# A change to a kernel

A Trainium2 kernel in Tile for eight cores. Each change is traced through the code before it is run; then its result is given, and at the end why.

## The inputs

From the reference program:

~~~python
D_MODEL = 1024
BATCH = 1
SEQ = 1024
DEPTH = 1
N_META = 16
BLK = 128
WINDOW = 128
ROPE_THETA = 10000.0
EPS = 1e-6
NEG_INF = -1e30
SWA_HQ = 8
SWA_HKV = 2
SWA_G = SWA_HQ // SWA_HKV
SWA_DH = 64
DIFF_H = 8
DIFF_DQ = 32
DIFF_DV = 2 * DIFF_DQ
IN_WIDTHS = (SWA_HQ * SWA_DH, SWA_HKV * SWA_DH, SWA_HKV * SWA_DH,
             DIFF_H * 2 * DIFF_DQ, DIFF_H * 2 * DIFF_DQ, DIFF_H * DIFF_DV)
IN_WIDTH = 2304
MIX_WIDTH = SWA_HQ * SWA_DH + DIFF_H * DIFF_DV
N_EXPERTS = 32
TOP_K = 4
D_FF = D_MODEL
SWIGLU_LIMIT = 7.0
SWIGLU_ALPHA = 1.702
MOE_BLK = 128
kernel_name = "hymba_swa_sink_diffattn_gptoss_moe"
_drawn_inputs = setup_float32
def setup_float32(seed: int = 0) -> dict:
    key = jax.random.key(0)
    ks = jax.random.split(key, 24)
    f32 = jnp.float32
    def nrm(k, shape, s):
        return jax.random.normal(k, shape, f32) * s
    def gain(k, shape):
        return 1.0 + 0.05 * jax.random.normal(k, shape, f32)
    return {
        "x": nrm(ks[0], (BATCH, SEQ, D_MODEL), 1.0),
        "meta_tokens": nrm(ks[1], (N_META, D_MODEL), 1.0),
        "g_attn": gain(ks[2], (DEPTH, D_MODEL)),
        "w_in": nrm(ks[3], (DEPTH, D_MODEL, IN_WIDTH), D_MODEL ** -0.5),
        "g_q_swa": gain(ks[4], (DEPTH, SWA_DH)),
        "g_k_swa": gain(ks[5], (DEPTH, SWA_DH)),
        "g_q_diff": gain(ks[6], (DEPTH, DIFF_DQ)),
        "g_k_diff": gain(ks[7], (DEPTH, DIFF_DQ)),
        "sink_swa": nrm(ks[8], (DEPTH, SWA_HQ), 0.5),
        "lambda_q1": nrm(ks[9], (DEPTH, DIFF_DQ), 0.1),
        "lambda_k1": nrm(ks[10], (DEPTH, DIFF_DQ), 0.1),
        "lambda_q2": nrm(ks[11], (DEPTH, DIFF_DQ), 0.1),
        "lambda_k2": nrm(ks[12], (DEPTH, DIFF_DQ), 0.1),
        "g_diff_head": gain(ks[13], (DEPTH, DIFF_DV)),
        "w_out": nrm(ks[14], (DEPTH, MIX_WIDTH, D_MODEL), MIX_WIDTH ** -0.5),
        "g_ffn": gain(ks[15], (DEPTH, D_MODEL)),
        "w_router": nrm(ks[16], (DEPTH, D_MODEL, N_EXPERTS), D_MODEL ** -0.5),
        "b_router": nrm(ks[17], (DEPTH, N_EXPERTS), 0.01),
        "w_mlp1": nrm(ks[18], (DEPTH, N_EXPERTS, D_MODEL, 2 * D_FF), D_MODEL ** -0.5),
        "b_mlp1": nrm(ks[19], (DEPTH, N_EXPERTS, 2 * D_FF), 0.02),
        "w_mlp2": nrm(ks[20], (DEPTH, N_EXPERTS, D_FF, D_MODEL), D_FF ** -0.5),
        "b_mlp2": nrm(ks[21], (DEPTH, N_EXPERTS, D_MODEL), 0.02),
    }
def setup_float32(seed=0):
    import zlib
    import numpy as np
    out = dict(_drawn_inputs(seed))
    spreads = {}
    factors = {'g_q_swa': 5.522,
     'g_k_swa': 3.717,
     'sink_swa': 8.0,
     'lambda_q2': 3.492,
     'b_mlp1': 5.73,
     'b_mlp2': 6.584}
    for name, (base, spread) in spreads.items():
        noise = np.random.default_rng([zlib.crc32(name.encode()), seed]).standard_normal(out[name].shape)
        drawn = base * np.exp(spread * noise) if base else spread * noise
        out[name] = __import__('jax').numpy.asarray(drawn.astype(out[name].dtype))
    for name, factor in factors.items():
        out[name] = (out[name] * factor).astype(out[name].dtype)
    return out
def setup_inputs():
    return {k: jnp.asarray(v).astype(jnp.bfloat16) for k, v in setup_float32(0).items()}
~~~

## The kernel

This version passes the check below. Parts that the changes do not touch are left out, as marked.

~~~python
import math
import numpy as np
import ml_dtypes
import concourse.bass as bass
from concourse import mybir
F32 = mybir.dt.float32
F16 = mybir.dt.float16
BF16 = mybir.dt.bfloat16
I32 = mybir.dt.int32
U32 = mybir.dt.uint32
OP = mybir.AluOpType
ACTF = mybir.ActivationFunctionType
AX = mybir.AxisListType.X
EPS = 1e-6
T = 1024
D = 1024
W = 256
# ... lines 18 to 35 left out
def kernel(tc, ins, outs):
    nc = tc.nc
    A = lambda k: ins[k][:]
    x = ins["x"][0]
    meta = ins["meta_tokens"][:, :]
    w_in = ins["w_in"][0]
    w_out = ins["w_out"][0]
    ident = np.eye(128, dtype=np.float32)
    ii, jj = np.meshgrid(np.arange(128), np.arange(128), indexing="ij")
    c_bf = np.concatenate(
        [ident, np.where(jj >= ii, 0.0, -1e30), np.where(jj <= ii, 0.0, -1e30)], axis=1
    ).astype(ml_dtypes.bfloat16)
    c_16 = np.concatenate(
        [ident, (ii < jj).astype(np.float32), np.broadcast_to(np.arange(128, dtype=np.float32), (128, 128)),
# ... lines 50 to 62 stand in the diff
    tokid = (np.arange(8)[None, None, :] * 128 + np.arange(128)[:, None, None] + np.zeros((1, 4, 1))).reshape(128, 32)
    c_32 = np.concatenate(
        [np.broadcast_to(reset.reshape(1, 32), (128, 32)), tokid,
         1024.0 + np.arange(128)[:, None], np.full((128, 64), -0.5), np.broadcast_to(np.arange(32.0), (128, 32)),
         1024.0 + np.arange(128)[:, None] + 128.0 * (np.arange(8)[None, :] % 2),
         np.broadcast_to(keyc, (128, 64)), np.eye(128, 32)],
        axis=1,
    ).astype(np.float32)
    d_rope = nc.inline_tensor(_rope_tables(), name="c_rope")
# ... lines 72 to 78 stand in the diff
    gated = nc.dram_tensor("gated", [1, 64], F16)
    pid = nc.sync.partition_id()
    per = tc.alloc_tile_pool(name="per", bufs=1)
    wps = [tc.alloc_tile_pool(name="wp0", bufs=1, side="right")]
    def ptile(shape, dt, name):
        return per.tile(shape, dt, name=name)
# ... lines 85 to 91 stand in the diff
    creset, ctok, cdump = c32[:, 0:32], c32[:, 32:64], c32[:, 64:65]
    cmh, ciota, cdump8 = c32[:, 65:129], c32[:, 129:161], c32[:, 161:169]
    ckey, cid32 = c32[:, 169:233], c32[:, 233:265]
    ctok16 = ptile([128, 32], F16, "ctok16")
    vecT = ptile([128, 8], F32, "vecT")
    x_own = ptile([128, D], BF16, "x_own")
    wo = ptile([128, 8, D], BF16, "wo")
    h_sb = ptile([128, D], F32, "h_sb")
    wr = ptile([128, 8, 32], BF16, "wr")
    br = ptile([1, 32], BF16, "br")
    gffn = ptile([128, D], BF16, "gffn")
    mixT = ptile([128, 8, 128], F16, "mixT")
    mixR = ptile([128, 8, 128], F16, "mixR")
    atp = tc.alloc_tile_pool(name="atp", bufs=1)
    ap1 = tc.alloc_tile_pool(name="ap1", bufs=1)
    ap2 = tc.alloc_tile_pool(name="ap2", bufs=2)
    psA = tc.alloc_tile_pool(name="psA", bufs=1, space=bass.MemoryType.PSUM)
    class Queue:
        last = None
        def dma_start(self, **kw):
            if self.last is None:
                r = nc.sync.dma_start(**kw)
            else:
                with tc.issue_after(self.last):
                    r = nc.sync.dma_start(**kw)
            self.last = r.ins
            return r
    sy = Queue()
    sy.dma_start(out=x_own[:], in_=x[bass.ds(pid * 128, 128), :])
    sy.dma_start(out=cbf[:], in_=d_bf[:, :])
    vrow = ap1.tile([8, 128], BF16, name="vrow")
    sy.dma_start(out=vrow[:], in_=A("g_attn").rearrange("o (t p) -> (o t) p", p=128))
    wcol = ap1.tile([128, 8, 2304], BF16, name="wcol")
    def load_cols(c0, n):
        sy.dma_start(out=wcol[:, :, c0:c0 + n], in_=w_in[:, c0:c0 + n].rearrange("(t p) f -> p t f", p=128))
    load_cols(0, 768)
    rope = ap1.tile([128, 2, 48], F32, name="rope")
    sy.dma_start(out=rope[:].rearrange("p a b -> p (a b)"), in_=d_rope[bass.ds(pid * 128, 128), :])
    ropem = ap1.tile([48, 2, 48], F32, name="ropem")
    sy.dma_start(out=ropem[:].rearrange("p a b -> p (a b)"), in_=d_rope[1024:1072, :])
    grow = ap1.tile([128, 192], BF16, name="grow")
    for dst, k, n in ((0, "g_q_diff", 32), (32, "g_q_swa", 64), (96, "g_k_diff", 32), (128, "g_k_swa", 64)):
        sy.dma_start(out=grow[:, dst:dst + n], in_=ins[k][0].partition_broadcast(128))
    xm = ap1.tile([48, D], BF16, name="xm")
    nc.gpsimd.memset(xm[:], 0.0)
    sy.dma_start(out=xm[0:16, :], in_=meta)
    sy.dma_start(out=xm[32:48, :], in_=meta)
    load_cols(768, 512)
    load_cols(1280, 512)
    sy.dma_start(out=c16[:], in_=d_16[:, :])
    load_cols(1792, 512)
    kv = pid // 4
    wm = ap1.tile([128, 8, 256], BF16, name="wm")
    for dst, off in ((0, pid * 64 + 1280), (64, kv * 64 + 512), (128, pid * 64 + 1792), (192, kv * 64 + 640)):
        sy.dma_start(out=wm[:, :, dst:dst + 64], in_=w_in[:, bass.ds(off, 64)].rearrange("(t p) f -> p t f", p=128))
    lamb = ap1.tile([128, 4, 32], BF16, name="lamb")
    for i, k in enumerate(("lambda_q1", "lambda_k1", "lambda_q2", "lambda_k2")):
        sy.dma_start(out=lamb[:, i, :], in_=ins[k][0].partition_broadcast(128))
    gdh = ap1.tile([128, 1], BF16, name="gdh")
    nc.gpsimd.memset(gdh[:], 1.0)
    sy.dma_start(out=gdh[64:128, :], in_=ins["g_diff_head"][0].unsqueeze(1))
    ghs = ap1.tile([128, 1], F32, name="ghs")
    nc.gpsimd.memset(ghs[:], 1.0)
    nc.gpsimd.memset(ghs[64:128, :], 1.0 - (0.8 - 0.6 * math.exp(-0.3 * 0)))
    sinkb = ap1.tile([128, 1], BF16, name="sinkb")
    sy.dma_start(out=sinkb[:], in_=ins["sink_swa"][0].partition_broadcast(128))
    sy.dma_start(out=c32[:], in_=d_32[:, :])
    sy.dma_start(out=cown[:], in_=d_own[bass.ds(pid * 128, 128), :])
    def load_bias(ev):
        brow = wps[0].tile([24, 128], BF16, name="brow", bufs=2)
        sy.dma_start(out=brow[0:16, :], in_=ins["b_mlp1"][0, bass.ds(ev, 1), :].rearrange("e (t p) -> (e t) p", p=128))
        sy.dma_start(out=brow[16:24, :], in_=ins["b_mlp2"][0, bass.ds(ev, 1), :].rearrange("e (t p) -> (e t) p", p=128))
        return brow
    def load_w1(b, ev):
        w1 = wps[b].tile([128, 8, 2048], BF16, name="w1")
        for q in range(4):
            sy.dma_start(out=w1[:, 2 * q:2 * q + 2, :],
                         in_=ins["w_mlp1"][0, bass.ds(ev, 1), q * 256:(q + 1) * 256, :].rearrange("e (t p) f -> p (e t) f", p=128))
        return w1
    def load_w2(b, ev):
        w2 = wps[b].tile([128, 8, 1024], BF16, name="w2")
        for q in range(2):
            sy.dma_start(out=w2[:, 4 * q:4 * q + 4, :],
                         in_=ins["w_mlp2"][0, bass.ds(ev, 1), q * 512:(q + 1) * 512, :].rearrange("e (t p) f -> p (e t) f", p=128))
        return w2
    send = atp.tile([128, 8, 386], F16, name="send")
    recv = atp.tile([128, 8, 386], F16, name="recv")
    QT = atp.tile([128, 1024], F16, name="QT")
    KZ = atp.tile([128, 3, 1024], F16, name="KZ")
    KM = atp.tile([128, 48], F16, name="KM")
    KaM = atp.tile([128, 16], F16, name="KaM")
    vm = atp.tile([48, 129], F16, name="vm")
    zt = per.tile([128, D], F16, name="zt")
# ... lines 185 to 195 left out
    def x_terms(xt, n, col, tag):
# ... lines 197 to 207 left out
        sx2 = ap1.tile([128, 3], F32, name=f"sx{tag}")
        nc.vector.tensor_scalar(sx2[:n, 0:1], ssx[:n, col:col + 1], EPS / D, EPS * EPS, OP.mult, OP.add)
        nc.vector.tensor_scalar(sx2[:n, 1:2], ssx[:n, col:col + 1], 1.0 / D, EPS, OP.mult, OP.add)
        nc.scalar.activation(sx2[:n, 1:2], sx2[:n, 1:2], ACTF.Sqrt)
        nc.vector.reciprocal(sx2[:n, 2:3], sx2[:n, 1:2])
        return hi, lo, sx2
    xh, xl, sxx = x_terms(x_own, 128, 0, "o")
    def tables(rp, n, tag):
        tcs = ap1.tile([n, 2, 192], F32, name=f"tcs{tag}")
        for base in (0, 96):
            for off, fo, hf in ((0, 0, 16), (32, 16, 32)):
                b = base + off
                g = grow[:n, b:b + 2 * hf].rearrange("p (b d) -> p b d", d=hf)
                nc.gpsimd.tensor_tensor(tcs[:, 0, b:b + 2 * hf].rearrange("p (b d) -> p b d", d=hf), g,
# ... lines 222 to 228 stand in the diff
        eng = nc.gpsimd if n == 128 else nc.vector
        sq = ap2.tile([128, 512], F32, name="sq")[:].rearrange("p (h d) -> p h d", d=hd)
        nc.scalar.activation(sq[:n, :nh], src, ACTF.Square)
        ss = ap2.tile([128, 16], F32, name="ss")
# ... lines 233 to 246 stand in the diff
        pp = psA.tile([128, 512], F32, name="pp", tag="g", bufs=3)
        ops = [(t, dt) for t in terms for dt in range(8)]
        for i, (t, dt) in enumerate(ops):
            nc.tensor.matmul(pp[:, 0:n], t[:, dt, :], wcol[:, dt, c0:c0 + n], start=i == 0, stop=i == len(ops) - 1)
        return pp
    p_qa = proj(0, 512, (xh, xl))
    norm_rope(p_qa[:].rearrange("p (h d) -> p h d", d=64), 128, 8, 64, sxx, tcs_o, 32,
              lambda t1, t2: nc.vector.tensor_tensor(send[:, :, 64:128], t1[:, :8], t2[:, :8], OP.add))
    p_ka = proj(512, 256, (xh, xl))
    def put_ka(t1, t2):
        b4 = lambda t: _bc(t[:, 0:2, :].unsqueeze(2), [128, 2, 4, 64])
        nc.vector.tensor_tensor(send[:, :, 192:256].rearrange("p (k r) d -> p k r d", r=4), b4(t1), b4(t2), OP.add)
    norm_rope(p_ka[:, 0:128].rearrange("p (h d) -> p h d", d=64), 128, 2, 64, sxx, tcs_o, 128, put_ka)
    nc.scalar.activation(send[:, :, 321:385].rearrange("p (k r) d -> p k r d", r=4),
# ... lines 261 to 268 left out
    norm_rope(p_kd[:].rearrange("p (h d) -> p h d", d=32), 128, 16, 32, sxx, tcs_o, 96,
              lambda t1, t2: nc.vector.tensor_tensor(o2v(128), h2(t1), h2(t2), OP.add))
    p_vd = proj(1792, 512, (xh,))
    nc.scalar.activation(send[:, :, 256:320], p_vd[:].rearrange("p (h d) -> p h d", d=64), ACTF.Copy, scale=sxx[:, 2:3])
    with tc.collective(replica_groups=GROUP, shared_outs=[recv[:]], sems=1) as cc:
        cc.remote_dma_broadcast_einops(recv[:], send[:], remote_sem=cc.sems[0], rearrange="R p S f -> S p R f")
        cc.wait_inc(cc.sems[0], 16, acquire=[recv[:]])
    mh, ml, sxm = x_terms(xm, 48, 1, "m")
    pm = psA.tile([48, 256], F32, name="pm", tag="m")
    for i, (t, dt) in enumerate([(t, dt) for t in (mh, ml) for dt in range(8)]):
        nc.tensor.matmul(pm[:], t[:, dt, :], wm[:, dt, :], start=i == 0, stop=i == 15)
    kmt = ap1.tile([48, 128], F16, name="kmt")
    norm_rope(pm[:, 0:64].rearrange("p (h d) -> p h d", d=32), 48, 2, 32, sxm, tcs_m, 96,
              lambda t1, t2: nc.vector.tensor_tensor(kmt[:, 0:64].rearrange("p (h d) -> p h d", d=32),
                                                     t1[:48, 0:2], t2[:48, 0:2], OP.add))
    norm_rope(pm[:, 64:128].rearrange("p (h d) -> p h d", d=64), 48, 1, 64, sxm, tcs_m, 128,
# ... lines 285 to 296 stand in the diff
    nc.vector.tensor_tensor(lprod[:], lv[:, :, 0, :], lv[:, :, 1, :], OP.mult)
# ... lines 298 to 304 stand in the diff
    nc.vector.tensor_scalar(nlam[:], nlam[:], -lam_init, None, OP.add)
    nc.vector.tensor_scalar(gvec[:], gdh[:], ghs[:, 0:1], None, OP.mult)
    sinkf = atp.tile([128, 2], F32, name="sinkf")
    nc.vector.tensor_copy(sinkf[:, 0:1], sinkb[:])
    nc.vector.tensor_scalar(sinkf[:, 1:2], sinkb[:], -1.0, None, OP.mult)
    def gate(src, col):
        sy.dma_start(out=gated[0:1, col:col + 8], in_=src)
    gate(recv[0:1, 0, 0:8], 0)
    for half in range(2):
        sy.dma_start(out=wo[half * 64:(half + 1) * 64],
                     in_=w_out[half * 512:(half + 1) * 512, :].rearrange("(r d) f -> d r f", d=64))
    sy.dma_start(out=wr[:], in_=ins["w_router"][0].rearrange("(t p) e -> p t e", p=128))
# ... lines 317 to 322 stand in the diff
    wps.append(tc.alloc_tile_pool(name="wp1", bufs=1, side="right"))
    ap1 = tc.alloc_tile_pool(name="ap1b", bufs=1)
    ap2 = tc.alloc_tile_pool(name="ap2b", bufs=2)
    psA = tc.alloc_tile_pool(name="psA2", bufs=1, space=bass.MemoryType.PSUM)
    nc.gpsimd.tensor_copy(ctok16[:], ctok)
    mixed = atp.tile([128, 8, 128], F16, name="mixed")
    negM = atp.tile([128, 8], F32, name="negM")
    rsum = ap1.tile([128, 8], F32, name="rsum")
    esink = ap1.tile([128, 8], F32, name="esink")
    for half in range(2):
        js = slice(half * 512, half * 512 + 512)
        tq = psA.tile([128, 4, 128], F16, name="tq", tag="o", bufs=2)
        tk = psA.tile([128, 4, 128], F16, name="tk", tag="st"[half])
        for r in range(4):
            nc.tensor.transpose(tk[:, r, :], recv[:, half * 4 + r, 128:256], id16)
        for r in range(4):
            nc.tensor.transpose(tq[:, r, :], recv[:, half * 4 + r, 0:128], id16)
        nc.vector.tensor_copy(KZ[0:32, 0, js], tk[0:32].rearrange("p r t -> p (r t)"))
        nc.scalar.copy(KZ[32:64, 1, js], tk[32:64].rearrange("p r t -> p (r t)"))
        nc.scalar.copy(QT[:, js], tq[:].rearrange("p r t -> p (r t)"))
        nc.vector.tensor_copy(KZ[64:128, 2, js], tk[64:128].rearrange("p r t -> p (r t)"))
    def swa(j):
# ... lines 345 to 360 left out
        nc.scalar.activation(P[:, 0:nk + 16], s_ps[:, 0:nk + 16], ACTF.Exp, bias=negM[:, j:j + 1], scale=0.125,
                             accum_out=rsum[:, j:j + 1])
# ... lines 363 to 371 left out
        for b in range(nb):
            nc.tensor.matmul(o_ps[:], PTs[:, b, :], recv[:, lo + b, 321:385], start=b == 0, stop=False)
        nc.tensor.matmul(o_ps[:], PTs[0:16, 3, :], vm[0:16, 65:129], start=False, stop=True)
        den = ap2.tile([128, 1], F32, name="den")
        nc.vector.tensor_tensor(den[:], esink[:, j:j + 1], rsum[:, j:j + 1], OP.add)
        nc.vector.reciprocal(den[:], den[:])
        nc.vector.tensor_scalar(mixed[:, j, 0:64], o_ps[:], den[:], None, OP.mult)
    for c in range(2):
        qs = slice(c * 512, (c + 1) * 512)
        PT = ap2.tile([128, 8, 2, 512], F16, name="PT")
        ov = [psA.tile([128, 4, 65], F32, name="o2", tag="o", bufs=2) for part in range(2)]
        def pv(kt):
            for part in range(2):
                for qt in range(4):
                    nc.tensor.matmul(ov[part][:, qt, :], PT[:, kt, part, qt * 128:(qt + 1) * 128], recv[:, kt, 256:321],
                                     start=False, stop=kt == 7, skip_group_check=True)
# ... lines 388 to 399 stand in the diff
                        nc.tensor.matmul(ov[part][:, qt, :], PTm[part * 32:part * 32 + 16, qt * 128:(qt + 1) * 128],
                                         vm[part * 32:part * 32 + 16, 0:65], start=qt == 0, stop=False,
                                         skip_group_check=True)
            else:
                pv(kt - 1)
# ... lines 405 to 410 stand in the diff
        nc.vector.tensor_scalar(rc[:, 1, :], rc[:, 1, :], nlam[:], None, OP.mult)
        od = ap2.tile([128, 2, 4, 64], F32, name="od")
        for part in range(2):
            nc.vector.tensor_tensor(od[:, part], ov[part][:, :, 0:64], _bc(rc[:, part, :].unsqueeze(2), [128, 4, 64]), OP.mult)
        nc.vector.tensor_tensor(od[:, 0], od[:, 0], od[:, 1], OP.add)
        nc.vector.tensor_tensor(od[:, 1], od[:, 0], od[:, 0], OP.mult)
        vs = ap2.tile([128, 4], F32, name="vs")
        nc.vector.tensor_reduce(vs[:], od[:, 1], axis=AX, op=OP.add)
# ... lines 419 to 424 stand in the diff
            nc.tensor.transpose(mt[:, qt, :], mixed[:, c * 4 + qt, :], id16)
        nc.vector.tensor_scalar(mixT[:, c * 4:c * 4 + 4, :], mt[:], gvec[:], None, OP.mult)
    with tc.collective(replica_groups=GROUP, shared_outs=[mixR[:]], sems=1) as cc:
        cc.remote_dma_broadcast_einops(mixR[:], mixT[:], remote_sem=cc.sems[0], rearrange="R p S f -> S p R f")
        cc.wait_inc(cc.sems[0], 16, acquire=[mixR[:]])
    psA.release()
# ... lines 431 to 446 stand in the diff
    for hf in range(2):
        nc.tensor.matmul(mps[hf][:], idb, x_own[:, hf * 512:(hf + 1) * 512], start=True, stop=False)
    for hf in range(2):
        for r in range(8):
            nc.tensor.matmul(mps[hf][:], mixR[:, r, :], wo[:, r, hf * 512:(hf + 1) * 512], start=False, stop=r == 7)
        nc.scalar.activation(junk2[:], mps[hf][:], ACTF.Square, accum_out=ssh[:, hf:hf + 1])
    nc.vector.tensor_tensor(ssh[:, 2:3], ssh[:, 0:1], ssh[:, 1:2], OP.add)
    nc.vector.tensor_scalar(ssh[:, 2:3], ssh[:, 2:3], 1.0 / D, EPS, OP.mult, OP.add)
    nc.gpsimd.tensor_tensor(ssh[:, 3:4], ssh[:, 2:3], cmh[:, 0:1], OP.pow)
    vtp = psM.tile([128, 8, 128], F16, name="vtp", tag="xp")
    vT = bp1.tile([128, 8, 128], F16, name="vT")
    for hf in range(2):
        cs = slice(hf * 512, (hf + 1) * 512)
        nc.vector.scalar_tensor_tensor(v16[:, cs], mps[hf][:], ssh[:, 3:4], gffn[:, cs], OP.mult, OP.mult)
        for dt in range(hf * 4, hf * 4 + 4):
            nc.tensor.transpose(vtp[:, dt, :], v16[:, dt * 128:(dt + 1) * 128], id16)
        nc.scalar.copy(vT[:, hf * 4:hf * 4 + 4, :], vtp[:, hf * 4:hf * 4 + 4, :])
    lgp = yps[0][:, 0:32]
# ... lines 465 to 472 stand in the diff
        lg = bp1.tile([128, 32], F32, name="lg")
        nc.vector.tensor_copy(lg[:], lgp)
        top = bp1.tile([128, 8], F32, name="top")
        tix = bp1.tile([128, 8], U32, name="tix")
# ... lines 477 to 480 left out
        nc.scalar.activation(ex[:], lg[:], ACTF.Exp, bias=ntop[:])
# ... lines 482 to 484 left out
        nc.vector.tensor_tensor(sel[:], _bc(ciota.unsqueeze(1), [128, 4, 32]), _bc(tixf[:].unsqueeze(2), [128, 4, 32]), OP.is_equal)
        selm = bp1.tile([128, 32], F32, name="selm")
        nc.vector.tensor_reduce(selm[:], sel[:].rearrange("p k e -> p e k"), axis=AX, op=OP.add)
        gs = bp1.tile([128, 1], F32, name="gs")
        nc.vector.scalar_tensor_tensor(ex[:], ex[:], 1.0, selm[:], OP.mult, OP.mult, accum_out=gs[:])
        nc.vector.reciprocal(gs[:], gs[:])
        gate_t = bp1.tile([128, 32], F32, name="gate_t")
        nc.vector.tensor_scalar(gate_t[:], ex[:], gs[:], None, OP.mult)
# ... lines 493 to 498 stand in the diff
    gidx = bp1.tile([128, 4, 8], U32, name="gidx")
# ... lines 500 to 505 stand in the diff
        nc.vector.tensor_reduce(Gsel[:, k, :], gm[:], axis=AX, op=OP.add)
    def slots(k0, K):
        n = K * 8
        col = 64 + k0 * 16
        gflat = Gsel[:, k0:k0 + K, :].rearrange("p e r -> p (e r)")
        m16 = bp1.tile([128, n], F16, name=f"m16_{k0}")
        nc.vector.tensor_scalar(m16[:], gflat, 0.0, None, OP.is_gt)
        cp1, cp0 = yps[0][:, col:col + n], yps[0][:, col + n:col + 2 * n]
        nc.tensor.matmul(cp1, ones16, m16[:], start=True, stop=True)
        nc.tensor.matmul(cp0, tri16, m16[:], start=True, stop=True)
        big = bp1.tile([128, n], F32, name=f"big{k0}")
        nc.vector.tensor_scalar(big[:], m16[:], -4096.0, 4096.0, OP.mult, OP.add)
        G16 = bp1.tile([128, n], F16, name=f"G16_{k0}")
# ... lines 519 to 537 left out
        for i in range(K):
            k = k0 + i
            Am = bp1.tile([128, 8, 128], F16, name="Am", tag="Am", bufs=2)
            nc.vector.tensor_tensor(Am[:], _bc(iota16.unsqueeze(1), [128, 8, 128]),
                                    _bc(dmf[:, 1, i * 8:i * 8 + 8].unsqueeze(2), [128, 8, 128]), OP.is_equal)
            tabp = psM.tile([128, 24], F32, name="tabp", tag="bp", bufs=2)
# ... lines 544 to 548 left out
            nc.vector.tensor_scalar(sx[:, k], tab[:, k, 2, :], -1.0, 1.0, OP.mult, OP.add)
            nc.vector.tensor_tensor(sx[:, k], sx[:, k], _bc(cdump, [128, 8]) if k < 3 else cdump8, OP.mult)
            nc.vector.tensor_tensor(sidx[:, k], sx[:, k], tab[:, k, 0, :], OP.add)
        ntot = incl[:].rearrange("p (e r) -> p e r", r=8)[:, :, 7]
        nc.vector.tensor_copy(ovf[:, k0:k0 + K], ntot)
        for p in range(4):
# ... lines 555 to 562 stand in the diff
    nc.tensor.matmul(call, ones16, mall[:], start=True, stop=True)
    cnt = bp1.tile([128, 32], F32, name="cnt")
    nc.vector.tensor_reduce(cnt[:], call.rearrange("p (r e) -> p e r", e=32), axis=AX, op=OP.add)
    key = bp1.tile([128, 32], F32, name="key")
    nc.vector.tensor_tensor(key[:], cnt[:], ckey[:, 0:32], OP.mult)
    nc.vector.tensor_tensor(key[:], key[:], ckey[:, 32:64], OP.add)
    colv = bp1.tile([32, 4], F32, name="colv")
    j32 = bp1.tile([32, 32], F32, name="j32")
    nc.vector.scalar_tensor_tensor(j32[:], key[0:32], 1.0, cid32[0:32], OP.mult, OP.mult, accum_out=colv[:, 0:1])
    nc.vector.scalar_tensor_tensor(j32[:], cnt[0:32], 1.0, cid32[0:32], OP.mult, OP.mult, accum_out=colv[:, 1:2])
    nc.vector.scalar_tensor_tensor(j32[:], key[0:32], colv[:, 0:1], ones16[0:32, 0:32], OP.is_gt, OP.mult, accum_out=colv[:, 2:3])
    perm = bp1.tile([32, 32], F16, name="perm")
    nc.vector.tensor_scalar(perm[:], ciota[0:32], colv[:, 2:3], None, OP.is_equal)
    ccol = bp1.tile([32, 128], F16, name="ccol")
    nc.vector.tensor_scalar(ccol[:], ones16[0:32, :], colv[:, 1:2], None, OP.mult)
    nc.tensor.matmul(yps[1][:, 256:288], ccol[:], perm[:], start=True, stop=True)
    nc.tensor.matmul(yps[1][:, 288:320], pidx16[0:32, :], perm[:], start=True, stop=True)
# ... lines 580 to 586 stand in the diff
    myr = bp1.tile([128, 1], F32, name="myr")
    oh8 = bp1.tile([128, 8], F32, name="oh8")
# ... lines 589 to 625 stand in the diff
        XT = bp2.tile([128, 8, W], BF16, name="XT")
        for s in range(2):
            xg = bp2.tile([128, D], F16, name="xg")
            nc.gpsimd.indirect_dma_start(xg[:], None, vall[:, :], bass.IndirectOffsetOnAxis(gidx[:, k, s0 + s:s0 + s + 1], 0))
            xp = psM.tile([128, 8, 128], F16, name="xp", tag="xp", bufs=1)
            for dt in range(8):
                nc.tensor.transpose(xp[:, dt, :], xg[:, dt * 128:(dt + 1) * 128], id16)
# ... lines 633 to 639 stand in the diff
        nc.vector.tensor_copy(vec[:], vp[:])
        nc.vector.tensor_scalar(vec[:, 8:16], vec[:, 8:16], 1.0, None, OP.add)
        nv = nc.tensor.value_load(cnti[0:1, k:k + 1, p:p + 1].rearrange("p a b -> p (a b)"), min_val=1, max_val=W)
        rg = nc.tensor.shape_register(k)
        nc.tensor.move_shape([rg], [[(1, nv)]])
        H = bp2.tile([128, 8, W], BF16, name="H")
        gl = bp2.tile([128, 8, W], F16, name="gl", bufs=1)
        sg = bp2.tile([128, 8, W], F16, name="sg", bufs=1)
        ln = bp2.tile([128, 8, W], F16, name="ln", bufs=1)
        for ft in range(8):
            mp = mps[turn[0] % 3]
# ... lines 651 to 683 left out
        if not last:
            for dt in range(8):
                mlp2(dt)
            for s in range(2):
                back(s, 0, 8, acc[:, :], False)
        else:
            for h in range(2):
                for c in range(2):
                    cs = slice(c * 256, (c + 1) * 256)
                    for m in (4, 2, 1):
                        nc.vector.tensor_tensor(rcv[h][:, 0:m, cs], rcv[h][:, 0:m, cs], rcv[h][:, m:2 * m, cs], OP.add)
                    hs = h_sb[:, h * 512 + c * 256:h * 512 + (c + 1) * 256]
                    nc.vector.tensor_tensor(hs, hs, rcv[h][:, 0, cs], OP.add)
            for h in range(2):
                for dt in range(h * 4, h * 4 + 4):
# ... lines 699 to 710 stand in the diff
                                                   rearrange="R (S p) f -> S p R f")
# ... lines 712 to 717 stand in the diff
            cc.remote_dma_broadcast_einops(rcv[h][:], acc2[h][0:T, :], remote_sem=cc.sems[h], rearrange="R (S p) f -> S p R f")
        for h in range(2):
            cc.wait_inc(cc.sems[h], 16, acquire=[rcv[h][:]])
    bp2.release()
    fp = tc.alloc_tile_pool(name="fp", bufs=1)
    every = [fp.tile([128, 8, 512], BF16, name=f"every{h}") for h in range(2)]
    for h in range(2):
        for r in range(8):
            nc.tensor.matmul(mps[h][:], id16, rcv[h][:, r, :], start=r == 0, stop=r == 7)
        nc.vector.tensor_tensor(fin[h][:], mps[h][:], h_sb[:, h * 512:(h + 1) * 512], OP.add)
# ... lines 728 to 733 left out
        sy.dma_start(out=outs[0][0].rearrange("(r p) f -> p r f", p=128)[:, :, h * 512:(h + 1) * 512], in_=every[h][:])
# ... lines 735 to 740 left out
~~~

## The check

Each version is built for the chip and then run in the instruction-level simulator with its race detector on. The run must end, and the outputs must be finite and agree with the reference within bounds. A version can fail by a data race, a semaphore race, a deadlock, NaN or inf, wrong values, a read of memory that it has not written, or a refusal by the build. The simulator fills memory that was never written with NaN and refuses most reads of bytes that still belong to an earlier tile. Tile gives a tile its slot at its first write; tiles of one tag take their slots in the order in which the code first writes them, while other ready work may be reordered; a deadlock over slots is found when the kernel is built.

## Change 1, to the kernel above

~~~diff
--- before.py
+++ after.py
@@ -50,13 +50,13 @@
          np.ones((128, 128), np.float32), ii.astype(np.float32)],
         axis=1,
     ).astype(np.float16)
-    own = np.zeros((8, 128, 42), np.float32)
+    own = np.zeros((8, 128, 72), np.float32)
     for c in range(8):
         own[c, :, c] = 1.0
         own[c, :, 8 + 4 * c] = 1.0
-        own[c, :, 40] = 4 * c
+        own[c, :, 40 + 4 * c + 1] = 1.0
     ei = np.arange(32)
-    is_dyn = ei % 4 != 0
+    is_dyn = ei % 4 >= 2
     keyc = np.concatenate([np.where(is_dyn, 32.0, 0.0), np.where(is_dyn, 31.0 - ei, -1.0 - ei)])
     reset = np.ones((4, 8), np.float32)
     reset[:, 0] = 0.0
@@ -72,7 +72,7 @@
     d_bf = nc.inline_tensor(c_bf, name="c_bf")
     d_16 = nc.inline_tensor(c_16, name="c_16")
     d_32 = nc.inline_tensor(c_32, name="c_32")
-    d_own = nc.inline_tensor(own.reshape(1024, 42), name="c_own")
+    d_own = nc.inline_tensor(own.reshape(1024, 72), name="c_own")
     vall = nc.dram_tensor("vall", [T, D], F16)
     acc = nc.dram_tensor("acc", [T + 128, D], F16)
     acc2 = [nc.dram_tensor(f"acc2_{h}", [T + 256, 512], F16) for h in range(2)]
@@ -85,7 +85,7 @@
     cbf = ptile([128, 384], BF16, "cbf")
     c16 = ptile([128, 640], F16, "c16")
     c32 = ptile([128, 32 + 32 + 1 + 64 + 32 + 8 + 64 + 32], F32, "c32")
-    cown = ptile([128, 42], F32, "cown")
+    cown = ptile([128, 72], F32, "cown")
     idb, mprev, mnext = cbf[:, 0:128], cbf[:, 128:256], cbf[:, 256:384]
     id16, tri16, iota16, ones16 = c16[:, 0:128], c16[:, 128:256], c16[:, 256:384], c16[:, 384:512]
     pidx16 = c16[:, 512:640]
@@ -222,7 +222,9 @@
                                         _bc(rp[:, 0, fo:fo + hf].unsqueeze(1), [n, 2, hf]), OP.mult)
                 nc.gpsimd.tensor_tensor(tcs[:, 1, b + hf:b + 2 * hf], g[:, 0, :], rp[:, 1, fo:fo + hf], OP.mult)
                 nc.vector.scalar_tensor_tensor(tcs[:, 1, b:b + hf], g[:, 1, :], -1.0, rp[:, 1, fo:fo + hf], OP.mult, OP.mult)
-        return tcs
+        t16 = ap1.tile([n, 2, 192], F16, name=f"t16{tag}")
+        nc.gpsimd.tensor_copy(t16[:], tcs[:])
+        return tcs, t16
     tcs_o = tables(rope, 128, "o")
     tcs_m = tables(ropem, 48, "m")
     def norm_rope(src, n, nh, hd, sxr, tcs, tb, outs_):
@@ -233,14 +235,17 @@
         nc.vector.tensor_reduce(ss[:n, :nh], sq[:n, :nh], axis=AX, op=OP.add)
         nc.scalar.activation(ss[:n, :nh], ss[:n, :nh], ACTF.Sqrt, bias=sxr[:n, 0:1], scale=1.0 / hd)
         nc.vector.reciprocal(ss[:n, :nh], ss[:n, :nh])
-        qn = ap2.tile([128, 512], F32, name="qn")[:].rearrange("p (h d) -> p h d", d=hd)
+        et = F16 if hd == 32 else F32
+        tcs = tcs[1 if hd == 32 else 0]
+        eng = nc.vector if hd == 32 else eng
+        qn = ap2.tile([128, 512], et, name=f"qn{hd}")[:].rearrange("p (h d) -> p h d", d=hd)
         nc.vector.tensor_tensor(qn[:n, :nh], src, _bc(ss[:n, :nh].unsqueeze(2), [n, nh, hd]), OP.mult)
         hf = hd // 2
-        t2 = ap2.tile([128, 512], F32, name="t2")[:].rearrange("p (h d) -> p h d", d=hd)
+        t2 = ap2.tile([128, 512], et, name=f"t2{hd}")[:].rearrange("p (h d) -> p h d", d=hd)
         for o in range(2):
             eng.tensor_tensor(t2[:n, :nh, o * hf:(o + 1) * hf], qn[:n, :nh, (1 - o) * hf:(2 - o) * hf],
                                     _bc(tcs[:, 1, tb + o * hf:tb + (o + 1) * hf].unsqueeze(1), [n, nh, hf]), OP.mult)
-        t1 = ap2.tile([128, 512], F32, name="t1")[:].rearrange("p (h d) -> p h d", d=hd)
+        t1 = ap2.tile([128, 512], et, name=f"t1{hd}")[:].rearrange("p (h d) -> p h d", d=hd)
         nc.vector.tensor_tensor(t1[:n, :nh], qn[:n, :nh], _bc(tcs[:, 0, tb:tb + hd].unsqueeze(1), [n, nh, hd]), OP.mult)
         outs_(t1, t2)
     def proj(c0, n, terms):
@@ -285,12 +290,15 @@
               lambda t1, t2: nc.vector.tensor_tensor(kmt[:, 64:128].rearrange("p (h d) -> p h d", d=64),
                                                      t1[:48, 0:1], t2[:48, 0:1], OP.add))
     nc.scalar.activation(vm[:, 0:64], pm[:, 128:192], ACTF.Copy, scale=sxm[:48, 2:3])
-    nc.scalar.activation(vm[:, 65:129], pm[:, 192:256], ACTF.Copy, scale=sxm[:48, 2:3])
+    meta_last = nc.scalar.activation(vm[:, 65:129], pm[:, 192:256], ACTF.Copy, scale=sxm[:48, 2:3])
     kmp = psA.tile([128, 48], F16, name="kmp", tag="m")
     nc.tensor.transpose(kmp[:], kmt[:], id16[0:48, 0:48])
     nc.vector.tensor_copy(KM[0:32, 0:16], kmp[0:32, 0:16])
     nc.vector.tensor_copy(KM[32:64, 32:48], kmp[32:64, 32:48])
     nc.vector.tensor_copy(KaM[64:128, :], kmp[64:128, 0:16])
+    warm = psA.tile([128, 512], F32, name="warm", tag="g", bufs=3)
+    for _ in range(11):
+        nc.tensor.matmul(warm[:], id16, send[:, 0:4, 128:256], start=True, stop=True)
     gvec = atp.tile([128, 1], F32, name="gvec")
     lprod = ap1.tile([128, 2, 32], F32, name="lprod")
     lv = lamb[:].rearrange("p (a b) d -> p a b d", b=2)
@@ -298,7 +306,8 @@
     lsum = ap1.tile([128, 2], F32, name="lsum")
     nc.vector.tensor_reduce(lsum[:], lprod[:], axis=AX, op=OP.add)
     lexp = ap1.tile([128, 2], F32, name="lexp")
-    nc.scalar.activation(lexp[:], lsum[:], ACTF.Exp)
+    with tc.issue_after(meta_last.ins):
+        nc.scalar.activation(lexp[:], lsum[:], ACTF.Exp)
     nlam = atp.tile([128, 1], F32, name="nlam")
     lam_init = 0.8 - 0.6 * math.exp(-0.3 * 0)
     nc.vector.tensor_tensor(nlam[:], lexp[:, 1:2], lexp[:, 0:1], OP.subtract)
@@ -317,6 +326,16 @@
     sy.dma_start(out=br[:], in_=A("b_router"))
     sy.dma_start(out=gffn[:], in_=ins["g_ffn"][0].partition_broadcast(128))
     weights = [(load_bias(pid * 4), load_w1(0, pid * 4), load_w2(0, pid * 4))]
+    for j in range(9):
+        sy.dma_start(out=acc[j * 128:(j + 1) * 128, :], in_=zt[:])
+    gb = ap1.tile([128, 4], F32, name="gb")
+    for i, c0 in ((0, 0), (1, 96)):
+        nc.vector.tensor_reduce(gb[:, i:i + 1], grow[:, c0:c0 + 32], axis=AX, op=OP.max, apply_absolute_value=True)
+    nc.vector.tensor_tensor(gb[:, 2:3], gb[:, 0:1], gb[:, 1:2], OP.mult)
+    dscale = atp.tile([128, 1], F32, name="dscale")
+    unsafe = atp.tile([128, 1], I32, name="unsafe")
+    nc.vector.tensor_scalar(dscale[:], gb[:, 2:3], 10.0 * 32 ** -0.5, 32 ** -0.5, OP.is_le, OP.mult)
+    nc.vector.tensor_scalar(unsafe[:], gb[:, 2:3], 10.0 * 32 ** -0.5, None, OP.is_gt)
     ap2.release()
     ap1.release()
     psA.release()
@@ -388,12 +407,12 @@
         stm = psA.tile([128, 2, 512], F32, name="stm", tag="big", bufs=2)
         nc.tensor.matmul(stm[0:48, 0, :], KM[:], QT[:, qs], start=True, stop=True)
         PTm = ap2.tile([48, 512], F16, name="PTm")
-        nc.scalar.activation(PTm[:], stm[0:48, 0, :], ACTF.Exp, scale=32 ** -0.5)
+        nc.scalar.activation(PTm[:], stm[0:48, 0, :], ACTF.Exp, scale=dscale[0:48, :])
         for kt in range(8):
             st = psA.tile([128, 2, 512], F32, name="st", tag="big", bufs=2)
             for part in range(2):
                 nc.tensor.matmul(st[:, part, :], KZ[:, part, kt * 128:(kt + 1) * 128], QT[:, qs], start=True, stop=True)
-            nc.scalar.activation(PT[:, kt], st[:], ACTF.Exp, scale=32 ** -0.5)
+            nc.scalar.activation(PT[:, kt], st[:], ACTF.Exp, scale=dscale[:])
             if kt == 0:
                 for part in range(2):
                     for qt in range(4):
@@ -405,6 +424,10 @@
             if kt % 2 == 0:
                 swa(c * 4 + kt // 2)
         pv(7)
+        if c == 1:
+            wst = psA.tile([128, 2, 512], F32, name="wst", tag="big", bufs=2)
+            for _ in range(9):
+                nc.tensor.matmul(wst[:, 0, :], id16, PT[:, 7, 1, :], start=True, stop=True)
         rc = ap2.tile([128, 2, 4], F32, name="rc")
         for part in range(2):
             nc.vector.reciprocal(rc[:, part, :], ov[part][:, :, 64])
@@ -419,6 +442,52 @@
         nc.vector.tensor_scalar(vs[:], vs[:], 1 / 64, 1e-5, OP.mult, OP.add)
         nc.gpsimd.tensor_tensor(vs[:], vs[:], cmh[:, 0:4], OP.pow)
         nc.vector.tensor_tensor(mixed[:, c * 4:c * 4 + 4, 64:128], od[:, 0], _bc(vs[:].unsqueeze(2), [128, 4, 64]), OP.mult)
+    redo = nc.values_load(unsafe[0:1, 0:1], min_val=0, max_val=1)
+    with tc.If(redo > 0):
+        for j in range(8):
+            ob = ap2.tile([128, 2, 64], F32, name="ob")
+            for part in range(2):
+                fs = psA.tile([128, 2, 512], F32, name="fs", tag="big", bufs=2)
+                fm = psA.tile([128, 16], F32, name="fm", tag="s")
+                q = QT[:, j * 128:(j + 1) * 128]
+                for hf in range(2):
+                    nc.tensor.matmul(fs[:, hf, :], q, KZ[:, part, hf * 512:(hf + 1) * 512], start=True, stop=True)
+                nc.tensor.matmul(fm[:], q, KM[:, part * 32:part * 32 + 16], start=True, stop=True)
+                mx3 = ap2.tile([128, 4], F32, name="mx3")
+                nc.vector.tensor_reduce(mx3[:, 0:1], fs[:].rearrange("p a b -> p (a b)"), axis=AX, op=OP.max)
+                nc.vector.tensor_reduce(mx3[:, 1:2], fm[:], axis=AX, op=OP.max)
+                nc.vector.tensor_tensor(mx3[:, 2:3], mx3[:, 0:1], mx3[:, 1:2], OP.max)
+                nc.vector.tensor_scalar(mx3[:, 3:4], mx3[:, 2:3], -(32 ** -0.5), None, OP.mult)
+                fP = ap2.tile([128, 1040], F16, name="fP")
+                nc.scalar.activation(fP[:, 0:1024], fs[:].rearrange("p a b -> p (a b)"), ACTF.Exp, bias=mx3[:, 3:4],
+                                     scale=32 ** -0.5, accum_out=mx3[:, 0:1])
+                nc.scalar.activation(fP[:, 1024:1040], fm[:], ACTF.Exp, bias=mx3[:, 3:4], scale=32 ** -0.5,
+                                     accum_out=mx3[:, 1:2])
+                nc.vector.tensor_tensor(mx3[:, 2:3], mx3[:, 0:1], mx3[:, 1:2], OP.add)
+                nc.vector.reciprocal(mx3[:, 2:3], mx3[:, 2:3])
+                fT = psA.tile([128, 8, 128], F16, name="fT", tag="t")
+                fTm = psA.tile([16, 128], F16, name="fTm", tag="s")
+                for kt in range(8):
+                    nc.tensor.transpose(fT[:, kt, :], fP[:, kt * 128:(kt + 1) * 128], id16)
+                nc.tensor.transpose(fTm[:], fP[:, 1024:1040], id16)
+                fS = ap2.tile([128, 8, 128], F16, name="fS")
+                fSm = ap2.tile([16, 128], F16, name="fSm")
+                nc.vector.tensor_copy(fS[:], fT[:])
+                nc.vector.tensor_copy(fSm[:], fTm[:])
+                fo = psA.tile([128, 64], F32, name="fo", tag="o", bufs=2)
+                for kt in range(8):
+                    nc.tensor.matmul(fo[:], fS[:, kt, :], recv[:, kt, 256:320], start=kt == 0, stop=False)
+                nc.tensor.matmul(fo[:], fSm[:], vm[0:16, 0:64], start=False, stop=True)
+                if part == 1:
+                    nc.vector.tensor_tensor(mx3[:, 2:3], mx3[:, 2:3], nlam[:], OP.mult)
+                nc.vector.tensor_scalar(ob[:, part, :], fo[:], mx3[:, 2:3], None, OP.mult)
+            nc.vector.tensor_tensor(ob[:, 0, :], ob[:, 0, :], ob[:, 1, :], OP.add)
+            vr = ap2.tile([128, 1], F32, name="vr")
+            nc.vector.scalar_tensor_tensor(ob[:, 1, :], ob[:, 0, :], 1.0, ob[:, 0, :], OP.mult, OP.mult, accum_out=vr[:])
+            nc.vector.tensor_scalar(vr[:], vr[:], 1 / 64, 1e-5, OP.mult, OP.add)
+            nc.gpsimd.tensor_tensor(vr[:], vr[:], cmh[:, 0:1], OP.pow)
+            nc.vector.tensor_scalar(mixed[:, j, 64:128], ob[:, 0, :], vr[:], None, OP.mult)
+    sy.last = None
     for c in range(2):
         mt = psA.tile([128, 4, 128], F16, name="mt", tag="st"[c])
         for qt in range(4):
@@ -431,16 +500,12 @@
     ap2.release()
     ap1.release()
     atp.release()
-    gate(mixR[0:1, 0, 0:8], 8)
-    for j in range(9):
-        sy.dma_start(out=acc[j * 128:(j + 1) * 128, :], in_=zt[:])
     bp1 = tc.alloc_tile_pool(name="bp1", bufs=1)
     psM = tc.alloc_tile_pool(name="psM", bufs=1, space=bass.MemoryType.PSUM)
     mps = [psM.tile([128, 512], F32, name=f"mp{i}") for i in range(3)]
     yps = [psM.tile([128, 512], F32, name=f"yp{i}") for i in range(2)]
-    for i in range(9):
-        nc.tensor.matmul((mps[2], yps[0], yps[1])[i % 3][:], id16, mixT[:, 0:4, :].rearrange("p a b -> p (a b)"),
-                         start=True, stop=True)
+    for i in range(3):
+        nc.tensor.matmul((mps[2], yps[0], yps[1])[i][:], id16, c16[:, 0:512], start=True, stop=True)
     junk2 = bp1.tile([128, 512], F16, name="junk2")
     ssh = bp1.tile([128, 4], F32, name="ssh")
     v16 = bp1.tile([128, D], F16, name="v16")
@@ -465,8 +530,6 @@
     for dt in range(8):
         nc.tensor.matmul(lgp, vT[:, dt, :], wr[:, dt, :], start=dt == 0, stop=False)
     nc.tensor.matmul(lgp, ones16[0:1, :], br[:], start=False, stop=True)
-    for hf in range(2):
-        nc.scalar.copy(h_sb[:, hf * 512:(hf + 1) * 512], mps[hf][:])
     Gall = bp1.tile([128, 8, 32], F32, name="Gall")
     with tc.collective(replica_groups=GROUP, shared_outs=[vall[:, :], Gall[:]], sems=2) as cc:
         cc.remote_dma_broadcast_einops(vall[:, :], v16[:], remote_sem=cc.sems[0], repeat="R p f -> S (R p) f")
@@ -493,6 +556,8 @@
         cc.remote_dma_broadcast_einops(Gall[:], gate_t[:], remote_sem=cc.sems[1], repeat="R p e -> S p R e")
         cc.wait_inc(cc.sems[1], 16, acquire=[Gall[:]])
         cc.wait_inc(cc.sems[0], 16, acquire=[vall[:, :]])
+    for hf in range(2):
+        nc.scalar.copy(h_sb[:, hf * 512:(hf + 1) * 512], mps[hf][:])
     Gsel = bp1.tile([128, 4, 8], F32, name="Gsel")
     cnti = bp1.tile([128, 4, 4], I32, name="cnti")
     tab = bp1.tile([128, 4, 3, 8], F32, name="tab")
@@ -500,6 +565,7 @@
     sx = bp1.tile([128, 4, 8], F32, name="sx")
     sidx = bp1.tile([128, 4, 8], U32, name="sidx")
     ovf = bp1.tile([128, 4], F32, name="ovf")
+    ovp = bp1.tile([128, 4, 4], I32, name="ovp")
     def select(k, onehot):
         gm = bp1.tile([128, 8, 32], F32, name="gm")
         nc.vector.tensor_tensor(gm[:], Gall[:], _bc(onehot.unsqueeze(1), [128, 8, 32]), OP.mult)
@@ -555,8 +621,10 @@
             cl = bp1.tile([128, K], F32, name=f"cl{k0}_{p}")
             nc.vector.tensor_scalar(cl[:], ntot, float(-W * p), 1.0, OP.add, OP.max)
             nc.vector.tensor_scalar(cnti[:, k0:k0 + K, p], cl[:], float(W), None, OP.min)
+            nc.vector.tensor_scalar(ovp[:, k0:k0 + K, p], ntot, float(W * p), None, OP.is_gt)
     select(0, cown[:, 8:40])
-    slots(0, 1)
+    select(1, cown[:, 40:72])
+    slots(0, 2)
     mall = bp1.tile([128, 256], F16, name="mall")
     nc.vector.tensor_scalar(mall[:], Gall[:].rearrange("p r e -> p (r e)"), 0.0, None, OP.is_gt)
     call = yps[1][:, 0:256]
@@ -580,7 +648,8 @@
     srt = bp1.tile([128, 2, 32], F32, name="srt")
     nc.vector.tensor_copy(srt[:], yps[1][:, 256:320].rearrange("p (a b) -> p a b", a=2))
     load = bp1.tile([128, 8], F32, name="load")
-    nc.vector.tensor_copy(load[:], cnt[:].rearrange("p (c f) -> p c f", f=4)[:, :, 0])
+    cnt4 = cnt[:].rearrange("p (c f) -> p c f", f=4)
+    nc.vector.tensor_tensor(load[:], cnt4[:, :, 0], cnt4[:, :, 1], OP.add)
     ck = bp1.tile([128, 8], F32, name="ck")
     cm = bp1.tile([128, 8, 8], F32, name="cm")
     cr = bp1.tile([128, 8], F32, name="cr")
@@ -589,37 +658,28 @@
     eidf = bp1.tile([128, 4], F32, name="eidf")
     eidi = bp1.tile([128, 4], I32, name="eidi")
     io8 = ciota[:, 0:8]
-    for r in range(3):
+    for r in range(2):
         rs = slice(8 * r, 8 * r + 8)
         nc.vector.scalar_tensor_tensor(ck[:], load[:], 8.0, io8, OP.mult, OP.add)
         nc.vector.tensor_tensor(cm[:], _bc(ck[:].unsqueeze(2), [128, 8, 8]), _bc(ck[:].unsqueeze(1), [128, 8, 8]), OP.is_gt)
         nc.vector.tensor_reduce(cr[:], cm[:], axis=AX, op=OP.add)
         nc.vector.scalar_tensor_tensor(oh8[:], cr[:], 1.0, cown[:, 0:8], OP.mult, OP.mult, accum_out=myr[:])
         nc.vector.tensor_scalar(oh8[:], io8, myr[:], None, OP.is_equal)
-        nc.vector.scalar_tensor_tensor(oh8[:], oh8[:], 1.0, srt[:, 1, rs], OP.mult, OP.mult, accum_out=eidf[:, r + 1:r + 2])
-        nc.vector.tensor_copy(eidi[:, r + 1:r + 2], eidf[:, r + 1:r + 2])
-        if r < 2:
+        nc.vector.scalar_tensor_tensor(oh8[:], oh8[:], 1.0, srt[:, 1, rs], OP.mult, OP.mult, accum_out=eidf[:, r + 2:r + 3])
+        nc.vector.tensor_copy(eidi[:, r + 2:r + 3], eidf[:, r + 2:r + 3])
+        if r < 1:
             nc.vector.tensor_tensor(cm[:], _bc(cr[:].unsqueeze(2), [128, 8, 8]), _bc(io8.unsqueeze(1), [128, 8, 8]), OP.is_equal)
             nc.vector.tensor_tensor(cm[:], cm[:], _bc(srt[:, 0, rs].unsqueeze(1), [128, 8, 8]), OP.mult)
             nc.vector.tensor_reduce(cr[:], cm[:], axis=AX, op=OP.add)
             nc.vector.tensor_tensor(load[:], load[:], cr[:], OP.add)
-    oh = bp1.tile([128, 32], F32, name="oh")
-    for k in range(1, 4):
-        nc.vector.tensor_scalar(oh[:], ciota, eidf[:, k:k + 1], None, OP.is_equal)
-        select(k, oh[:])
-    slots(1, 3)
-    ovi = bp1.tile([128, 1], I32, name="ovi")
-    ovm = bp1.tile([128, 1], F32, name="ovm")
-    nc.vector.tensor_reduce(ovm[:], ovf[:], axis=AX, op=OP.max)
-    nc.vector.tensor_scalar(ovi[:], ovm[:], float(W), None, OP.is_gt)
     rcv = [bp1.tile([128, 8, 512], F16, name=f"rcv{h}") for h in range(2)]
     bp2 = tc.alloc_tile_pool(name="bp2", bufs=2)
     nc.scalar.activation(ssh[:, 0:1], gate_t[:, 0:1], ACTF.Sigmoid)
-    for j in range(16):
-        sy.dma_start(out=acc2[j // 8][(j % 8) * 128:(j % 8 + 1) * 128, :], in_=zt[:, 0:512])
     turn = [0, 0]
-    evs = [pid * 4]
-    for k in range(1, 4):
+    evs = [pid * 4, pid * 4 + 1]
+    gate(Gall[0:1, 0, 0:4].bitcast(F16), 8)
+    weights.append((load_bias(evs[1]), load_w1(1, evs[1]), load_w2(1, evs[1])))
+    for k in range(2, 4):
         ev = nc.sync.value_load(eidi[0:1, k:k + 1], min_val=0, max_val=31)
         evs.append(ev)
     def gather(k, s0):
@@ -633,7 +693,7 @@
             nc.vector.tensor_copy(XT[:, :, s * 128:(s + 1) * 128], xp[:])
         return XT
     def expert(k, p, brow, w1, w2, XT):
-        last = k == 3
+        last = k == 3 and p == 0
         vp = psM.tile([128, 24], BF16, name="vp", tag="bp", bufs=2)
         nc.tensor.transpose(vp[:], brow[:], idb[0:24, 0:24])
         vec = bp2.tile([128, 24], F32, name="vec")
@@ -699,12 +759,25 @@
                     mlp2(dt)
                 sc = [back(s, h * 4, h * 4 + 4, acc2[h][:, :], True) for s in range(2)]
                 tc.declare_no_dep(sc[1].ins, sc[0].ins, reason="the two tiles hold different tokens and dump rows")
-    XTs = [gather(0, 0)]
+    def overflow():
+        over = nc.values_load(ovi[0:1, 0:1], min_val=0, max_val=1)
+        with tc.If(over > 0):
+            for k in range(4):
+                for p in range(1, 4 if k < 3 else 2):
+                    more = nc.values_load(ovp[0:1, k:k + 1, p:p + 1].rearrange("p a b -> p (a b)"), min_val=0, max_val=1)
+                    with tc.If(more > 0):
+                        sy.last = None
+                        expert(k, p, load_bias(evs[k]), load_w1(0, evs[k]), load_w2(0, evs[k]), gather(k, 2 * p))
+        sy.last = None
+    XTs = [gather(0, 0), gather(1, 0)]
     for k in range(4):
-        if k > 0:
+        if k >= 2:
             weights.append((load_bias(evs[k]), load_w1(k % 2, evs[k]), load_w2(k % 2, evs[k])))
             XTs.append(gather(k, 0))
         if k == 3:
+            for j in range(16):
+                sy.dma_start(out=acc2[j // 8][(j % 8) * 128:(j % 8 + 1) * 128, :], in_=zt[:, 0:512])
+            overflow()
             with tc.collective(replica_groups=GROUP, shared_outs=[rcv[0][:], rcv[1][:]], sems=2) as cc:
                 for h in range(2):
                     cc.remote_dma_broadcast_einops(rcv[h][:], acc[0:T, h * 512:(h + 1) * 512], remote_sem=cc.sems[h],
@@ -712,6 +785,16 @@
                 for h in range(2):
                     cc.wait_inc(cc.sems[h], 16, acquire=[rcv[h][:]])
         expert(k, 0, *weights[k], XTs[k])
+        if k == 0:
+            oh = bp1.tile([128, 32], F32, name="oh")
+            for k in range(2, 4):
+                nc.vector.tensor_scalar(oh[:], ciota, eidf[:, k:k + 1], None, OP.is_equal)
+                select(k, oh[:])
+            slots(2, 2)
+            ovi = bp1.tile([128, 1], I32, name="ovi")
+            ovm = bp1.tile([128, 1], F32, name="ovm")
+            nc.vector.tensor_reduce(ovm[:], ovf[:], axis=AX, op=OP.max)
+            nc.vector.tensor_scalar(ovi[:], ovm[:], float(W), None, OP.is_gt)
     fin = [bp1.tile([128, 512], BF16, name=f"fin{h}") for h in range(2)]
     with tc.collective(replica_groups=GROUP, shared_outs=[rcv[0][:], rcv[1][:]], sems=2) as cc:
         for h in range(2):
~~~

### Trace

**Step 1. Hunks in order.**
- `own` and `cown` go from 42 to 72 columns; `is_dyn` becomes `ei % 4 >= 2`.
- `tables` returns a pair with an F16 copy; `norm_rope` uses F16 tiles `qn32`, `t232`, `t132` and VectorE for hd 32.
- `warm`: 11 matmuls, tag "g". `lexp` is queued behind `meta_last`.
- `acc` zeroing moves before attention; `gb`, `dscale`, `unsafe` are new; both diff exponentials take `dscale`.
- `wst`, tag "big"; a `redo` If recomputes the diff heads; `sy.last = None` follows.
- `gate(mixR…)` goes; warm-up matmuls drop from nine to three.
- The `h_sb` copies move after the Gall collective.
- `ovp` is new; `slots(0,2)` early, `slots(2,2)` after expert 0; two dynamic rounds.
- Gate on Gall, early second weights, late `acc2` zeroing, `overflow()`, `last` needs `p == 0`.

**Step 2. Constants.** `own[c,:,40+4c+1]` reaches 40+28+1=69, below 72. `select(1, cown[:, 40:72])` is a 32-wide one-hot of expert 4c+1. `cown[:, 0:8]` and `8:40` keep their meaning, and the removed value column 40 has no printed reader. Dynamic experts number 16. Their keys are 32·cnt+31−ei, distinct and nonnegative; static keys are −1−ei. Ranks 0–15 are therefore dynamic, and `rs` covers 0:8 and 8:16. Rounds r=0,1 fill columns 2 and 3 of `eidf` and `eidi`, the ones read by the later `oh` and by `value_load`. Each of the 32 experts is served once.

**Step 3. F16 rope.** Is `tcs` fully written before `tensor_copy(t16, tcs)`? Bases 0 and 96 with widths 32 and 64 fill 0:192 of plane 0; plane 1 gets both halves from the GpSimd and VectorE writes. Yes. All callers pass `tcs_o` or `tcs_m` as pairs, and `tcs[1 if hd == 32 else 0]` unpacks them before use. VectorE may read `src` from PSUM: a single PSUM input, with `ss` in SBUF. Magnitudes stay near sqrt(32), and the result went to F16 `send` or `kmt` anyway. Precision loss is of F16 rounding size.

**Step 4. Warm matmuls.** `send[:, 0:4, 128:256]` is 512 columns, one bank. Its bytes come from the kd lambda (`o2v(128)`) and `put_ka` (192:256), both earlier. The collective only reads `send`. Every matmul starts a new group and nobody reads `warm`. `wst[:, 0, :]` takes a 2-bank "big" slot after `st` is consumed; its operand `PT[:, 7, 1, :]` was written by the kt=7 exponential.

**Step 5. Scale guard.** `grow` columns 0:32 and 96:128 are the diff gains, about 1 ± 0.05 and not among the scaled factors. The product of maxima is near 1.27, against 10·32^-0.5 = 1.768. So `dscale` = 1·32^-0.5, the old constant, and `unsafe` = 0. `gb` is in `ap1` before its release; the two survivors are in `atp`. A [P,1] fp32 scale pointer is legal: the Trainium skill's ScalarE page allows scale as a per-partition pointer operand. `dscale[0:48, :]` matches 48 rows.

**Step 6. The redo block, which is built even though it is skipped.** PSUM: "big" 2×2 banks, "o" 2, "s" 1, "t" 1, total 8, unchanged. Tag "s" with one slot holds `fm`, then `fTm`: `fm` is last read by the second exponential, before `fTm`'s transpose; `fTm` is copied to `fSm` before the next `fm`. No cycle. `fT` is 8·128·2 = 2048 bytes, one bank. GpSimd touches only `vr` and `cmh`, both SBUF. When skipped, `mixed` keeps the main path's values.

**Step 7. Does attention's SBUF still fit?** Bytes per partition:
- `per`: 768+1280+1060+288+64+32+2048+16384+4096+512+64+2048+2048+2048+2048 = 34788.
- `wp0` 32768+16384+512 = 49664; `wp1` 49152.
- `atp`: 6176·2+2048+6144+96+32+258+24+2048+32 = 23034.
- `ap2b`, one copy: `PT` 16384, `PTm` 1024, `od` 2048, `P` about 800, `PTs` 1024, small ones about 96, giving 21376. New: `ob` 512, `fP` 2080, `fS` 2048, `fSm` 256, `mx3` and `vr` 20, giving 4916. Two copies: 52584.
- `ap1b` seen: 64.

The sum is 209286; 32-byte padding adds some 350. The limit is about 208 KiB, so roughly 3200 bytes stay. `P`'s and `PTs`'s declarations and any other `swa` tiles are left out (lines 345–371), so this is close but not over on what is printed.

**Step 8. DMA queue and Ifs.** Could `issue_after` tie an instruction to one in another block? After each If, `sy.last = None`; inside each inner overflow If it is reset first. The `acc` zeroing covers rows 0:1152 and precedes the first accumulation, with `zt` in `per`. The removed mixR gate ordered only later DMAs of the `sy` queue. The new gate moves 4 fp32 viewed as 8 F16 into `gated[0:1, 8:16]`, shapes equal.

**Step 9. Moved PSUM readers.** `mps[0]` and `mps[1]` are copied to `h_sb` after the collective but before any expert writes those tiles; the dependency orders it. The three warm-ups still write all 512 columns of `mps[2]`, `yps[0]`, `yps[1]`, with operand `c16[:, 0:512]` loaded.

**Step 10. `slots` after expert 0.** For k0=2, K=2: n=16, col=96, so `cp1` is 96:112 and `cp0` is 112:128 of `yps[0]`, overlapping the expert's outputs, so ordering follows from tracked overlap. The inner `for k in range(2, 4)` leaves k=3, but nothing later in that trip reads k and the outer iterator gives 1 next. `ovi` is bound at trip 0, before `overflow()` at trip 3. All of `gidx`, `cnti`, `sidx` for k=2 are produced before `gather(2, 0)` in trip 2.

**Step 11. Slots of the overflow experts.** At trip 3, `XT` of k=3 and its `brow` stay live across the If, each using one of two slots. Ten inner experts each need one more `XT` and `brow`. Slots come from a free pool, so each takes the one freed by its predecessor. `w1`/`w2` use `wps[0]`, vacated by expert 2, while k=3 sits in `wps[1]`. No cycle.

**Step 12. Overflow contents.** For k=3, p=1, a `cdump8` row can reach 1279 while `acc` has 1152 rows: out of range if executed. Does it run? Mean load is 4096/32 = 128 with near-uniform random routing; 256 is far away. `ovi` is 0, so this latent error is not met. `acc2` zeroing precedes expert 3's writes into it.

**Step 13. Weighing.** No fault is met on the printed lines with these inputs. The riskiest new access is `expert(k, p, …)` in the nested Ifs with k=3's tiles held; the free slot left by expert 2 and the zero `ovi` close it. The residual risk is a build refusal on space in attention, or an unexpected interaction of Ifs with outstanding transfers. The forecast is a pass.

Verdict before the run: it passes the check (chance of passing: 71 in 100).

### Result

The version deadlocked.

~~~text
concourse.bass_interp.DeadlockException: Deadlock detected!
Tile brow_3166 (needed by I-3150, BassTileConditionalBlock from kernel.py::764) is waiting for a slot of tag 'brow' (without tag= or offset=, a tile's tag is its name) of pool 'wp0' (bufs=2); only 1 of that tag's slots is held (by brow_3080), but this control-flow block can't start until as many are free as its body uses.
If the tiles on a line above must be live at the same time, raise bufs= for their tag or give some of them another tag.
Core 0, ins I-6483, InstRemoteDMABroadcastHostgenTriggerAnt from kernel.py::783 deadlocked waiting for instruction I-6466, InstDMACopy from kernel.py::742 to complete in instruction I-6483
Core 0, ins I-6483, InstRemoteDMABroadcastHostgenTriggerAnt from kernel.py::783 deadlocked waiting for instruction I-5148, InstDMACopy from kernel.py::742 to complete in instruction I-6483
Core 0, ins I-6483, InstRemoteDMABroadcastHostgenTriggerAnt from kernel.py::783 deadlocked waiting for instruction I-3469, InstDMACopy fro
~~~

## Trying a fix

The message says that the block at line 764, `with tc.If(over > 0)` in `overflow()`, cannot start: its body wants both slots of tag `brow` in `wp0` (bufs=2), and `brow_3080` holds one. Ten inner experts each call `load_bias`, so the body uses both. The holder is the bias tile for k=3, loaded by `weights.append` just before `overflow()` and read only by `expert(3, 0, …)` after it: a cycle. The cut lines about 783 follow from it. Step 11 counted one slot passed from expert to expert, but a block reserves all that its body uses. The change set this off by placing `overflow()` after the k=3 loads. `XT` has the same slip: two slots, k=3's tile held, ten gathers in the body. Both tiles must be first written after the block. `w1` and `w2` of k=3 lie in `wp1`, which the body never touches, so their prefetch can stay in front.

~~~diff
--- before.py
+++ after.py
@@ -773,10 +773,12 @@
     for k in range(4):
         if k >= 2:
-            weights.append((load_bias(evs[k]), load_w1(k % 2, evs[k]), load_w2(k % 2, evs[k])))
+            w12 = (load_w1(k % 2, evs[k]), load_w2(k % 2, evs[k]))
+            if k == 3:
+                for j in range(16):
+                    sy.dma_start(out=acc2[j // 8][(j % 8) * 128:(j % 8 + 1) * 128, :], in_=zt[:, 0:512])
+                overflow()
+            weights.append((load_bias(evs[k]), w12[0], w12[1]))
             XTs.append(gather(k, 0))
         if k == 3:
-            for j in range(16):
-                sy.dma_start(out=acc2[j // 8][(j % 8) * 128:(j % 8 + 1) * 128, :], in_=zt[:, 0:512])
-            overflow()
             with tc.collective(replica_groups=GROUP, shared_outs=[rcv[0][:], rcv[1][:]], sems=2) as cc:
                 for h in range(2):
~~~

At the If, the `brow` and `XT` tiles of experts 0 to 2 have had their last use and none of k=3 exists, so both slots of each tag come free. `w1` and `w2` of `wp0` are free after expert 2. No tile or byte is added, and `sy.last = None` precedes the later bias load. The risk is a fault that the deadlock hid: another held tag in left-out lines, attention's values, or an ordering across the Ifs. A pass is more likely than not. Chance of passing: 74 in 100.

The patched version passed the check.

The run confirms that building `brow` and `XT` of k=3 after the block ends the deadlock; it was not run on a chip. The patch cures the fault: k=3's bias load and gather now come after the block. "Both tiles must be first written after the block" is too strong: the message also names another tag as a cure. The dump rows of step 12 still want mending.

## Why change 1 failed

The deciding rule is in the message: a control-flow block can't start while, for any tag, tiles that it does not use hold slots that its whole body needs. A tile filled before the block cannot give its slot back in time if its last read has to come after the block. On the printed lines of the kernel before the change, no `tc.If` stood between the loads of an expert and that expert, so nothing held a slot across a block.

On a chip. The build stops while the instructions are being ordered, so no program exists and nothing reaches a chip.

The trace in hindsight. Step 11 reached the right place and closed it wrongly: "Slots come from a free pool, so each takes the one freed by its predecessor. … No cycle." It treated the ten inner experts as ordinary code taking slots one at a time, without asking what the enclosing `tc.If` needs before it starts. An `If` is scheduled as a discrete unit.

Step 13 then closed the risk with "the free slot left by expert 2 and the zero `ovi`". The first is a single slot, fewer than the body uses. The second is a run-time value and cannot affect slot allocation during the build. Its "No fault is met on the printed lines" was therefore false.

Step 12's latent fault remains in the patched version, which leaves the dump-row and `acc` lines alone. For k=3, p=1, rows up to 1279 would exceed the 1152 of `acc`. The pass does not test this if, as step 12 expects, no expert overflows with these inputs.

To carry over. When a change puts tile allocations inside a `tc.If`, count for each tag the slots the whole body uses against those left free by tiles that are filled before the block and read only after it. A condition that is false at run time does not excuse the build from this count.
